# A change to a kernel

A Trainium2 kernel in raw Bass. Each change is traced through the code before it is run; then its result is given, and at the end why.

## The inputs

From the reference program:

~~~python
D_MODEL = 1024
BATCH = 1
SEQ = 256
DEPTH = 1
HEAD_DIM = 64
ROT_DIM = HEAD_DIM // 4
ROPE_THETA = 500000.0
NORM_EPS = 1e-6
NEG_INF = -1e30
BIG = 1e30
A_HEADS = 8
A_BLOCK = 256
A_TOPK = 3
A_QBLOCK = 64
B_HEADS = 8
B_KV_HEADS = 2
B_GROUP = B_HEADS // B_KV_HEADS
CMP_LEN = 32
CMP_STRIDE = 16
CMP_HIDDEN = 256
SLC_BLOCK = 64
SLC_TOPN = 16
WINDOW = 512
B_QBLOCK = 64
PEER_HEADS = 8
PEER_NKEYS = 128
PEER_N = PEER_NKEYS * PEER_NKEYS
PEER_QDIM = 256
PEER_HALF = PEER_QDIM // 2
PEER_TOPK = 16
PEER_CHUNK = 128
A_WIDTH = A_HEADS * HEAD_DIM
B_WIDTH = B_HEADS * HEAD_DIM
B_KV_WIDTH = B_KV_HEADS * HEAD_DIM
N_BRANCH = 2
IN_COLS = 3 * A_WIDTH + B_WIDTH + 6 * B_KV_WIDTH + 3 * B_HEADS + N_BRANCH * D_MODEL
DEPTH_2 = 2
N_MIXERS = 2
N_ATTN_LAYERS = (DEPTH_2 + 1) // 2
N_POOL_LAYERS = DEPTH_2 // 2
GRID_W = 64
EPS = 1e-6
N_HEADS = D_MODEL // HEAD_DIM
N_KV_HEADS = 4
GQA_GROUP = N_HEADS // N_KV_HEADS
Q_BLOCK = 128
ROPE_THETA_2 = 10000.0
ROPE_PAIRS = HEAD_DIM // 4
def setup_inputs(seed=0):
    out = dict(first_inputs(seed))
    for name, value in second_inputs(seed + 1).items():
        if name != "x":
            out[name + "_2"] = value
    return out
def setup_inputs(seed=0):
    import zlib
    import numpy as np
    out = dict(_drawn_inputs(seed))
    spreads = {}
    factors = {'b_merge': 2.994,
     'a_q_g': 4.592,
     'a_k_g': 3.921,
     'b_q_g': 3.898,
     'b_kc_g': 6.066,
     'b_ks_g': 5.519,
     'b_kw_g': 5.397,
     'cmp_pos_k': 4.72,
     'cmp_k_b1': 8.0,
     'cmp_k_b2': 8.0,
     'cmp_v_b1': 5.614,
     'cmp_v_b2': 3.386,
     'attn_norm_2': 4.946,
     'attn_q_gain_2': 8.0,
     'attn_k_gain_2': 7.574,
     'xattn_norm_2': 7.773,
     'mem_norm_2': 5.405,
     'ffn_conv_b_2': 3.004}
    for name, (base, spread) in spreads.items():
        noise = np.random.default_rng([zlib.crc32(name.encode()), seed]).standard_normal(out[name].shape)
        drawn = base * np.exp(spread * noise) if base else spread * noise
        out[name] = __import__('jax').numpy.asarray(drawn.astype(out[name].dtype))
    for name, factor in factors.items():
        out[name] = (out[name] * factor).astype(out[name].dtype)
    return out
~~~

## The kernel

This version passes the check below. Parts that the changes do not touch are left out, as marked.

~~~python
from contextlib import ExitStack
import numpy as np
import concourse.bass as bass
from concourse import mybir
F32 = mybir.dt.float32
F32R = mybir.dt.float32r
U32 = mybir.dt.uint32
BF16 = mybir.dt.bfloat16
ALU = mybir.AluOpType
ACT = mybir.ActivationFunctionType
AXX = mybir.AxisListType.X
P = 128
S = 256
T = S // P
D = 1024
KD = D // P
# ... lines 17 to 28 left out
N_CMP = (S - CMP_LEN) // CMP_STRIDE + 1
PEER_HEADS, NKEYS, TOPK = 8, 128, 16
# ... lines 31 to 36 left out
POOL_WINDOWS = (2, 4, 8, 16)
GRID_W = 64
UNIT_COLS = 1024
# ... lines 40 to 45 stand in the diff
def weight_units():
    out = [("win", n, q) for n in range(N_WIN) for q in range(4)] + [("mg", c) for c in range(8)]
    out += [("cmp", kv, q) for kv in range(2) for q in range(4)] + [("mg", c) for c in range(8, 16)]
    out += [("up", f) for f in range(KD)] + [("out", k) for k in range(KD)] + [("wq", c) for c in range(16)]
    out += [("xk", 0, c) for c in range(KD)] + [("xv", 0, k) for k in range(KD)]
    out += [("xk", 1, c) for c in range(KD)]
    out += [("qkv", n, q) for n in range(3) for q in range(4)]
    out += [("xv", 1, k) for k in range(KD)]
    for i in range(DEPTH2):
        out += [("wo", k) for k in range(KD)] if i == 0 else [("pool", g) for g in range(2)]
        out += [("xq", i, c) for c in range(KD)] + [("xo", i, k) for k in range(KD)]
        out += [("ffu", i, c) for c in range(2 * NF)] + [("ffd", i, k) for k in range(NF)]
    return out
UNITS = weight_units()
UNIT = {name: n for n, name in enumerate(UNITS)}
# ... lines 61 to 66 stand in the diff
    out += [(("mg", g), "a") for g in range(4)]
    out += [(("hid", kv), "d") for kv in range(2)] + [(("mg", 4), "a")]
    out += [(("hidT", kv), "d") for kv in range(2)] + [(("mg", 5), "a")]
    out += [(("c2", kv), "d") for kv in range(2)] + [(("mg", 6), "a")]
    out += [(("kcT",), "d"), (("mg", 7), "a")]
    out += [(("qkt", m), "a") for m in range(7)]
    out += [(("scmp", g), "d") for g in range(KV_HEADS)] + [(("ya", p), "d") for p in range(4)]
    out += [(("pct", m), "a") for m in range(4)] + [(("yb", r), "d") for r in range(4)]
# ... lines 75 to 81 stand in the diff
        if i == 0:
            out += [(("qkt2", m), "a") for m in range(5)] + [(("y2", p), "d") for p in range(8)]
# ... lines 84 to 89 left out
GROUP = {name: q for q, (name, _) in enumerate(GROUPS)}
# ... lines 91 to 93 left out
    return who, sum(1 for _, w in GROUPS[:q + 1] if w == who)
NORMS = ["norm1", "mem", "norm2", "attn", "x0", "ffn0", "pool", "x1", "ffn1", "final"]
TURNS = ["norm1", "norm2", "mem0", "mem1", "attn", "x0", "ffn0", "x1", "ffn1"]
GAINS_OF = TURNS + ["pool"]
# ... lines 98 to 100 left out
    def __init__(self, at=0):
        self.at = at
# ... lines 103 to 105 left out
SM = Columns()
IDENT, EPSC, GAINS, IOTA = SM.take(P), SM.take(1), SM.take(len(GAINS_OF) * KD), SM.take(NKEYS)
# ... lines 108 to 114 left out
def block_stack(nc: bass.Bass, x, mem, weights, expert_u, expert_v, small, layer1, band, wide_gains, out):
    with ExitStack() as ctx:
        def sb(name, shape, dt=F32):
            return ctx.enter_context(nc.sbuf_tensor(name, shape, dt))
        def sem(name):
            return ctx.enter_context(nc.semaphore(name))
        smalls = sb("smalls", [P, SM.at])
# ... lines 122 to 130 stand in the diff
        ident = smalls[:, IDENT]
        iota = smalls[:, IOTA]
        eps = smalls[:, EPSC]
        gains = smalls[:, GAINS].rearrange("p (n k) -> p n k", k=KD)
        conv = smalls[:, CONV].rearrange("p (i f c) -> p i f c", i=DEPTH2, c=4)
        pkeys = smalls[:, PKEYS].rearrange("p (h n) -> p h n", h=2)
        rope1 = smalls[:, ROPE1].rearrange("p (c t j) -> p c t j", c=2, t=T)
        rope2 = smalls[:, ROPE2].rearrange("p (c t a j) -> p c t a j", c=2, t=T, a=2)
        def tensor(scope, name, *dims, dt=F32):
            return scope.enter_context(nc.sbuf_tensor(name, [P, *dims], dt))
# ... lines 141 to 147 left out
        def f32(ap):
            return ap.bitcast(F32)
# ... lines 150 to 168 left out
        c.at = 20 * S
        rtmp1 = area(attn1, c, 4, T, N_NORMED, 8)
        c.at = 20 * S
        blocks = area(attn1, c, 2, 16, 2, N_CMP)
        c.at = 20 * S + 2048
# ... lines 174 to 199 left out
        choice = ExitStack()
        Hp = tensor(choice, "Hp", T, D)
        memN = tensor(choice, "memN", T, D)
        memT = tensor(choice, "memT", 2, KD, S, dt=F32R)
# ... lines 204 to 218 left out
        i16b = area(pick, c, TOPK * T * PEER_HEADS, dt=BF16).rearrange("p (j s t h) -> p j s t h", j=TOPK, s=2, t=T)
        onehot16 = pq[:, :, :].rearrange("p a t -> p (a t)").bitcast(BF16).rearrange("p (j n) -> p j n", j=TOPK)
# ... lines 221 to 226 stand in the diff
        run = ExitStack()
        gates = tensor(run, "gates", NKEYS, S)
# ... lines 229 to 234 stand in the diff
        H2 = tensor(second, "H2", T, D)
        kv_in = tensor(second, "kv_in", 2, 2048)
        kxT = kv_in[:, 0, :].rearrange("p (k s) -> p k s", k=KD)
# ... lines 238 to 241 left out
        inner = ExitStack()
        oT = tensor(inner, "oT", 2, KD, S, dt=F32R)
# ... lines 244 to 269 left out
        def sb_raw(u):
            slot = u % RAW
            if u < FIRST2:
                return raw0[:, slot, :] if slot < 4 else raw1a[:, slot - 4, :]
            return raw1b[:, slot, :] if slot < 4 else raw0[:, slot - 4, :]
        in_x, in_x2 = [sem(f"in_x{t}") for t in range(T)], sem("in_x_again")
        in_small, in_more, in_layer1 = sem("in_small"), sem("in_more"), sem("in_layer1")
        in_mem, in_band, in_wide, in_kv = sem("in_mem"), sem("in_band"), sem("in_wide"), sem("in_kv")
        w_landed = [sem(f"w_landed{s}") for s in range(RAW)]
        w_hi, w_freed = sem("w_hi_made"), sem("w_freed")
        w_lo_even, w_lo_odd, w_lo_choice = sem("w_lo_by_vector"), sem("w_lo_by_pool"), sem("w_lo_even_by_pool")
        u_landed = [sem(f"u_landed{s}") for s in range(2)]
        v_landed = [sem(f"v_landed{s}") for s in range(2)]
# ... lines 283 to 288 stand in the diff
        norm_a, norm_d = sem("norm_hi_by_scalar"), sem("norm_lo_by_vector")
        wide_done, wide_out = sem("wide_done"), sem("wide_out")
        head_sq, head_sum, head_root, head_done = sem("head_sq"), sem("head_sum"), sem("head_root"), sem("head_done")
        pads = sem("key_pads_zeroed")
        gate3_done, blocks_done, merged_done = sem("gate3_done"), sem("blocks_done"), sem("merged_done")
        cmp_gelu, cmp_sum, cmp_root = sem("cmp_gelu"), sem("cmp_sum"), sem("cmp_root")
        cmp_key, cmp_less, cmp_exp, cmp_prob = sem("cmp_key"), sem("cmp_less"), sem("cmp_exp"), sem("cmp_prob")
# ... lines 296 to 302 stand in the diff
        conv_a, conv_d, conv_s, conv_m = sem("conv_mid"), sem("conv_sum"), sem("conv_silu"), sem("conv_mul")
        pool_hi, pool_lo = sem("pool_hi"), sem("pool_lo")
        pool_done, final_h = sem("pool_done"), sem("final_h")
        chain = sem("vector_chain")
        stored = [sem(f"stored{n}") for n in range(2 * T)]
        def bank(name):
            return PS[4 + GROUP[name] % RING]
        def wait_full(eng, name):
            eng.wait_ge(bank_full, sum(1 for n, _ in GROUPS[:GROUP[name] + 1] if n[0] not in ("ya", "yb", "y2", "yx")))
        def wait_freed(eng, name):
            who, count = freed(GROUP[name])
            eng.wait_ge(bank_freed[who], count)
        def wait_wide(eng, name):
            eng.wait_ge(wide_out, 4 * (WIDE.index(name) + 1))
        def wait_wide_done(eng, name, t):
            eng.wait_ge(wide_done, T * WIDE.index(name) + t + 1)
        def lo_made(u):
            if u % 2:
                return w_lo_odd, u // 2 + 1
            if CHOICE <= u < FIRST2:
                return w_lo_choice, (u - CHOICE) // 2 + 1
# ... lines 324 to 330 stand in the diff
                wait_wide_done(eng, "peer", T - 1)
        def wait_first_units_used(eng):
            for u in (CHOICE - 2, FIRST2 - 2, FIRST2 - 1):
                eng.wait_ge(*lo_made(u))
# ... lines 335 to 402 left out
        USES = {
# ... lines 404 to 420 left out
        def _(sp):
            def load(n, u):
                sp.dma_start(sb_raw(u), weights[n]).then_inc(w_landed[u % RAW], 16)
            def load_turns(n0, n1):
                with sp.Fori(n0 // RAW, n1 // RAW) as i:
                    for s in range(RAW):
                        made, count = lo_made(n0 + s - RAW)
                        sp.wait_ge(made, i * (RAW // 2) + (count - n0 // 2))
                        load(i * RAW + s, n0 + s)
# ... lines 430 to 433 left out
            sp.dma_start(smalls[:, SMALL1:], small[:, SMALL1:]).then_inc(in_more, 16)
            sp.dma_start(consts1, layer1).then_inc(in_layer1, 16)
            for u in range(4, RAW):
# ... lines 437 to 461 stand in the diff
            sp.wait_ge(x_parked, 16)
            sp.wait_ge(m_parked, 16)
            for i in range(PRELOAD, NKEYS // 2):
                n = i - PRELOAD
                for s in range(2):
                    experts(i * 2 + s, s)
                if n == 0:
                    sp.wait_ge(a_mul, 2 * PRELOAD - 4)
                if n < 4:
                    load(FIRST2 + n, FIRST2 + n)
                elif n < 6:
                    sp.dma_start(X2[:, n - 4, :], park[0][:, (n - 4) * D:(n - 3) * D]).then_inc(in_x2, 16)
                elif n < 10:
                    sp.dma_start(memT2_flat[:, (n - 6) * 1024:(n - 5) * 1024],
# ... lines 476 to 482 stand in the diff
            def load_units(u0, u1):
                for u in range(u0, u1):
                    sp.wait_ge(*lo_made(u - RAW))
                    load(u, u)
            n = FIRST2 + RAW
# ... lines 488 to 508 left out
        def _(pe):
            state = {"frees": 0}
            def mm(out, lhsT, rhs, start, stop, **kw):
                ins = pe.matmul(out, lhsT, rhs, start=start, stop=stop, **kw)
                if state["frees"]:
                    ins.then_inc(w_freed, 1)
                    state["frees"] = 0
                return ins
# ... lines 517 to 520 left out
            def weights_of(*name):
                u = UNIT[name]
                pe.wait_ge(*lo_made(u))
# ... lines 524 to 527 left out
            def open_bank(name):
                q = GROUP[name]
                if q >= RING:
                    wait_freed(pe, GROUPS[q - RING][0])
                return PS[4 + q % RING]
            def turn(name, H):
                for t in range(T):
                    pe.wait_ge(norm_h, T * NORMS.index("mem" if name[:3] == "mem" else name) + t + 1)
                    for b in range(4):
                        for k in range(2):
                            c = 2 * b + k
                            ins = pe.transpose(PS[b][:, (k * T + t) * P:(k * T + t + 1) * P],
                                               H[:, t, c * P:(c + 1) * P], ident)
                        if t == T - 1:
                            ins.then_inc(norm_t, 1)
# ... lines 543 to 602 left out
            def attention(use):
                jobs, _, Pb, Tb = USES[use]
# ... lines 605 to 682 left out
            for kv in range(2):
# ... lines 684 to 689 left out
                ins.then_inc(bank_full, 1)
# ... lines 691 to 695 left out
            ins.then_inc(bank_full, 1)
            merge_gates([7])
            pe.wait_ge(head_done, 4)
            for m in range(7):
# ... lines 700 to 704 left out
                ins.then_inc(bank_full, 1)
            wait_freed(pe, ("qkt", 3))
            wait_freed(pe, ("kcT",))
            for h in range(B_HEADS):
# ... lines 709 to 714 left out
                if r == 3:
                    ins.then_inc(bank_full, 1)
# ... lines 717 to 720 left out
            for f in range(KD):
# ... lines 722 to 727 left out
                ins.then_inc(bank_full, 1)
            wide("out", ("out",), merged, KD, lambda k: pe.wait_ge(merged_done, k + 1))
            turn("norm2", Hp)
            pe.wait_ge(in_more, 16)
            for m in range(8):
                hp, t = m // 2, m % 2
                if t == 0:
                    feature_groups(("pq",), ("wq",), range(2 * hp, 2 * hp + 2), HT, "norm2")
                b = open_bank(("sc", m))
                wait_freed(pe, ("pq", 2 * hp + 1))
# ... lines 738 to 777 stand in the diff
                    if stop and t:
# ... lines 779 to 795 stand in the diff
            times_v(NKEYS - 1, 1, stop=True)
            pe.wait_ge(in_memT, 64)
            def mem_keys(gs):
                for g in gs:
                    pe.wait_ge(wide_out, 4 * WIDE.index("peer") + GROUP["xk", 1, g] % RING + 1)
                    feature_groups(("xk", 1), ("xk", 1), [g], oT)
            mem_keys(range(2))
            turn("attn", H2)
# ... lines 804 to 806 left out
            for m in range(5):
# ... lines 808 to 813 left out
                ins.then_inc(bank_full, 1)
# ... lines 815 to 818 left out
            wide("wo", ("wo",), oT, KD, lambda k: wait_freed(pe, ("y2", k)))
            for i in range(DEPTH2):
                if i:
                    pe.wait_ge(norm_h, 2 * (NORMS.index("pool") + 1))
                    pe.wait_ge(in_band, 16)
                    for g in range(4):
# ... lines 825 to 829 left out
                        ins.then_inc(bank_full, 1)
                    def maps(t, g2, w):
# ... lines 832 to 838 left out
                        ins.then_inc(bank_full, 1)
# ... lines 840 to 854 left out
                wide(f"xo{i}", ("xo", i), oT, KD, lambda k: wait_freed(pe, ("yx", i, k // 2)))
# ... lines 856 to 859 left out
        def _(pool):
            def lo_turn(i, n0, slots):
                for s in slots:
                    pool.wait_ge(w_hi, i * RAW + (s + 1))
                    pool.tensor_tensor(wsplit[:, s % NSPLIT, 1, :], sb_raw(n0 + s), f32(wsplit[:, s % NSPLIT, 0, :]),
                                       ALU.subtract).then_inc(lo_made(n0 + s)[0], 1)
# ... lines 866 to 868 left out
            with pool.Fori(CHOICE // RAW, FIRST2 // RAW) as i:
                lo_turn(i, CHOICE, range(RAW))
            wait_first_units_used(pool)
            wait_freed(pool, ("et", 2))
            for g in range(S // 4):
                if g >= 2:
                    pool.wait_ge(hot_full, g - 1)
# ... lines 876 to 882 stand in the diff
                        .then_inc(u_lo, 1)
            turns = len(UNITS) // RAW
            with pool.Fori(FIRST2 // RAW, turns) as i:
                lo_turn(i, FIRST2, odd)
            lo_turn(turns, FIRST2, range(1, len(UNITS) % RAW, 2))
        @block.scalar
        def _(act):
            split, limit = [0], [FIRST2]
            def split_to(u1):
                for u in range(split[0], min(u1, limit[0])):
                    act.wait_ge(w_landed[u % RAW], 16 * (u // RAW + 1))
                    if FIRST2 <= u < FIRST2 + NSPLIT:
                        wait_expert_slot(act, u)
                    elif u >= NSPLIT:
                        act.wait_ge(w_freed, u - NSPLIT + 1)
                    act.activation(wsplit[:, u % NSPLIT, 0, :], sb_raw(u), ACT.Copy).then_inc(w_hi, 1)
                    split[0] = u + 1
            def full(name):
                split_to(units_to(name) + 3)
                wait_full(act, name)
            def norm_sums(name, src, H, ready):
# ... lines 904 to 908 left out
                for t in range(T):
                    ready(t)
                    act.activation(H[:, t, :], src[:, t, :], ACT.Square, accum_out=stat[:, t:t + 1]).then_inc(norm_sq, 1)
# ... lines 912 to 914 left out
            def after_wide(name):
                return lambda t: act.wait_ge(wide_out, 4 * WIDE.index(name) + 2 * (t + 1))
            def norm_out(name, dst):
                i, n = TURNS.index(name), GAINS_OF.index(name)
                for b in range(4):
                    act.wait_ge(norm_t, 4 * i + b + 1)
                    for c in (2 * b, 2 * b + 1):
                        act.activation(dst[:, 0, c, :], PS[b][:, (c % 2) * S:(c % 2 + 1) * S], ACT.Copy,
                                       scale=gains[:, n, c:c + 1]).then_inc(norm_a, 1)
            def copy_bank(name, dst, width=512, rows=P, scale=1.0):
                full(name)
                src = bank(name)[0:rows, 0:width]
                if len(dst.shape) == 3:
                    src = src.rearrange("p (a b) -> p a b", a=dst.shape[1])
                act.activation(dst, src, ACT.Copy, scale=scale).then_inc(bank_freed["a"], 1)
            def copy_keys(name, dst):
                full(name)
                src = bank(name)[:, :].rearrange("p (a b) -> p a b", a=2)
                act.activation(dst[0:HD, 0:4:2, :], src[0:HD], ACT.Copy)
                act.activation(dst[HD:P, 1:4:2, :], src[HD:P], ACT.Copy).then_inc(bank_freed["a"], 1)
# ... lines 935 to 940 left out
            def attention(use):
                jobs, Sb, Pb, Tb = USES[use]
                j0, n = JOBS[use], len(jobs)
                for step in range(n + 2):
                    if step < n:
# ... lines 946 to 949 left out
                        for t in range(T):
                            w = seen(use, t)
                            src = Sb[:, j % 2, t, 0:w] if Sb is not None else PS[j % 2][:, t * S:(t + 1) * S]
                            ins = act.activation(Pb[:, j % 3, t, 0:w], src, ACT.Exp, bias=att[:, 0, j % 4, t:t + 1],
                                                 scale=1.0 if Sb is None else -1.0, accum_out=att[:, 1, j % 4, t:t + 1])
# ... lines 955 to 966 left out
            act.dma_start(smalls[:, 0:SMALL1], small[:, 0:SMALL1]).then_inc(in_small, 16)
# ... lines 968 to 971 left out
            for n in range(N_WIN):
# ... lines 973 to 975 left out
                ins.then_inc(bank_freed["a"], 1)
# ... lines 977 to 982 left out
            def merge_gates(gs):
                for g in gs:
# ... lines 985 to 989 left out
                    ins.then_inc(bank_freed["a"], 1)
            merge_gates(range(4))
            split_to(units_to(("hid", 1)) + 3)
            for kv in range(2):
                wait_freed(act, ("hid", kv))
                act.activation(hid[0:2 * N_CMP, kv, :], hid[0:2 * N_CMP, kv, :], ACT.Gelu_apprx_tanh).then_inc(cmp_gelu, 1)
# ... lines 996 to 999 left out
            act.activation(cst[0:N_CMP, 1, :], cst[0:N_CMP, 0, :], ACT.Sqrt, bias=eps[0:N_CMP], scale=1.0 / HD).then_inc(cmp_root, 1)
# ... lines 1001 to 1011 left out
            act.wait_ge(merged_done, KD)
            act.dma_start(memN[:, :, :], mem.rearrange(tokens_first, p=P)).then_inc(in_mem, 16)
            split_to(UNIT["out", 4])
            norm_sums("mem", memN, Hp, lambda t: act.wait_ge(in_mem, 16))
            split_to(units_to(("out",)) + 2)
            norm_sums("norm2", X1, Hp, after_wide("out"))
# ... lines 1018 to 1030 stand in the diff
            act.dma_start(park[1], kout[:, :, :].rearrange("p k s -> p (k s)")).then_inc(k_parked, 16)
            split_to(FIRST2)
            for t in range(T):
                wait_wide_done(act, "xv0", t)
                for h in range(2):
                    act.activation(Hp[:, t, h * 512:(h + 1) * 512], PS[2 * t + h][:, :], ACT.Copy).then_inc(wide_out, 1)
# ... lines 1037 to 1042 stand in the diff
            act.wait_ge(x_parked, 16)
            act.wait_ge(k_parked, 16)
            act.wait_ge(m_parked, 16)
# ... lines 1046 to 1078 stand in the diff
            split_to(FIRST2 + 2)
            norm_sums("attn", X2, H2, after_wide("peer"))
            split_to(FIRST2 + 4)
            def mem_keys(gs):
                for g in gs:
                    copy_bank(("xk", 1, g), kout2[:, 2 * g:2 * g + 2, :])
            mem_keys(range(2))
            norm_out("attn", HT)
            mem_keys(range(2, 4))
            wait_freed(act, ("xk", 1, 3))
# ... lines 1089 to 1093 left out
            for t in range(T):
                wait_wide_done(act, "xv1", t)
                for h in range(2):
                    act.activation(H2[:, t, h * 512:(h + 1) * 512], PS[2 * t + h][:, :], ACT.Copy).then_inc(wide_out, 1)
# ... lines 1098 to 1107 left out
            for i in range(DEPTH2):
                if i:
                    norm_sums("pool", X2, H2, after_wide("ffd0"))
                    split_to(UNIT["pool", 0] + 3)
                    for g in range(4):
                        full(("pm", g))
                        for c in range(2):
                            ct = 2 * g + c
                            ins = act.activation(oT[:, 0, ct, :], bank(("pm", g))[:, c * S:(c + 1) * S], ACT.Copy,
                                                 scale=gains[:, GAINS_OF.index("pool"), ct:ct + 1])
# ... lines 1118 to 1150 left out
        def _(dve):
# ... lines 1152 to 1159 left out
            def full(name):
                split_to(units_to(name) + 3)
                wait_full(dve, name)
# ... lines 1163 to 1174 left out
            def norm_out(name, dst):
                split_to(units_of_turn(name))
                i, n = TURNS.index(name), GAINS_OF.index(name)
                for b in range(4):
                    dve.wait_ge(norm_a, KD * i + 2 * b + 2)
                    for c in (2 * b, 2 * b + 1):
                        dve.scalar_tensor_tensor(out=dst[:, 1, c, :], in0=PS[b][:, (c % 2) * S:(c % 2 + 1) * S],
                                                 scalar=gains[:, n, c:c + 1], in1=f32(dst[:, 0, c, :]), op0=ALU.mult,
                                                 op1=ALU.subtract).then_inc(norm_d, 1)
# ... lines 1184 to 1293 left out
            for kv in range(2):
                full(("win2", kv))
                for g in range(KV_HEADS):
                    for kh in range(2):
                        src = bank(("win2", kv))[:, g * P + 8 * kh:g * P + 8 * kh + 8 * N_CMP]
# ... lines 1299 to 1331 left out
            for g in range(KV_HEADS):
                full(("scmp", g))
                src = bank(("scmp", g))[:, 0:4 * T * 16].rearrange("p (r t n) -> p r t n", r=4, t=T)[:, :, :, w]
# ... lines 1335 to 1407 left out
            for m in range(8):
                wait_freed(dve, ("sc", m))
                t = m % 2
# ... lines 1411 to 1417 stand in the diff
                for rows_i, width, to in cand_rows(cand[:, t]):
                    n = rows_i.stop - rows_i.start
                    ins = dve.tensor_tensor(to, v16[:, t, :, 0, rows_i].unsqueeze(3).to_broadcast([P, PEER_HEADS, n, width]),
                                            v16[:, t, :, 1, 0:width].unsqueeze(2).to_broadcast([P, PEER_HEADS, n, width]), ALU.add)
# ... lines 1422 to 1435 left out
            dve.tensor_tensor(tvk[:, :, :, :], by_rank(tv[:, :, :, :]),
                              gsum[:, 1, :, :].unsqueeze(2).to_broadcast([P, T, TOPK, PEER_HEADS]), ALU.mult).then_inc(ex_done, 1)
            wait_first_units_used(dve)
# ... lines 1439 to 1468 stand in the diff
            weigh(NKEYS - 2, 0)
            v_second_part(NKEYS - 1, 1)
            weigh(NKEYS - 1, 1)
            split[0], limit[0] = FIRST2, len(UNITS)
            split_to(FIRST2 + 1)
            dve.wait_ge(in_x2, 32)
            for t in range(T):
                wait_wide_done(dve, "peer", t)
                for h in range(2):
                    o = X2[:, t, h * 512:(h + 1) * 512]
                    dve.tensor_tensor(o, o, PS[4 + 2 * t + h][:, :], ALU.add).then_inc(wide_out, 1)
# ... lines 1480 to 1494 left out
            for i in range(DEPTH2):
                if i:
                    norm_scale("pool", X2, H2)
                    for g in range(4):
                        dve.wait_ge(pool_hi, g + 1)
                        for c in range(2):
                            ct = 2 * g + c
                            ins = dve.scalar_tensor_tensor(
                                out=oT[:, 1, ct, :], in0=bank(("pm", g))[:, c * S:(c + 1) * S],
                                scalar=gains[:, GAINS_OF.index("pool"), ct:ct + 1], in1=f32(oT[:, 0, ct, :]),
                                op0=ALU.mult, op1=ALU.subtract).then_inc(pool_lo, 1)
                        dve.wait_ge(pool_lo, 2 * g + 2)
                        dve.sem_inc(bank_freed["d"], 1)
                    dve.wait_ge(in_wide, 16)
                    for t in range(T):
                        for g2 in range(2):
# ... lines 1511 to 1513 left out
                            dve.tensor_tensor(tmp, bank(("py", t, g2))[:, :], wideg[:, 0, cols],
                                              ALU.mult).then_inc(bank_freed["d"], 1)
# ... lines 1516 to 1564 left out
def rows(w, n, k):
    full = np.zeros((w.shape[0], n), np.float32)
# ... lines 1567 to 1570 left out
    at = np.cumsum([0, 512, 512, 512, 512, 128, 128, 128, 128, 128, 128, 24])
# ... lines 1572 to 1603 left out
def tables():
# ... lines 1605 to 1612 left out
    tokens = np.arange(S)
# ... lines 1614 to 1627 left out
def lay_out(a):
# ... lines 1629 to 1633 left out
    gains = [gain_of[n] for n in GAINS_OF]
# ... lines 1635 to 1667 left out
~~~

## The check

Each version is built for the chip and then run in the instruction-level simulator with its race detector on. The run must end, and the outputs must be finite and agree with the reference within bounds. A version can fail by a data race, a semaphore race, a deadlock, NaN or inf, wrong values, a read of memory that it has not written, or a refusal by the build. The simulator fills memory that was never written with NaN and refuses most reads of bytes that still belong to an earlier tile.

## Change 1, to the kernel above

~~~diff
--- before.py
+++ after.py
@@ -40,6 +40,7 @@
 RAW = 8
 NSPLIT = 4
 BEGIN = 2
+SCALED = 2
 POOL_TOKEN = 3
 CAND_ROWS = ((0, 1, TOPK), (1, 3, 8), (4, 4, 4), (8, 8, 1))
 N_CAND = sum(n * width for _, n, width in CAND_ROWS)
@@ -61,6 +62,8 @@
 CHOICE = UNIT[("wq", 0)]
 FIRST2 = UNIT[("xk", 1, 0)]
 PRELOAD = 48
+EARLY, BEFORE = 16, 8
+STEP_GROUPS = 60
 def bank_groups():
     out = [(("win", n, t), "da"[t]) for n in range(N_WIN) for t in range(T)]
     out += [(("win2", kv), "d") for kv in range(2)]
@@ -75,7 +78,8 @@
     out += [(("up", f), "d") for f in range(KD)]
     for hp in range(4):
         out += [(("pq", g), "a") for g in (2 * hp, 2 * hp + 1)] + [(("sc", m), "a") for m in (2 * hp, 2 * hp + 1)]
-    out += [(("xk", 0, g), "a") for g in range(4)] + [(("et", m), "a") for m in range(3)]
+    out += [(("xk", 0, g), "a") for g in range(4)] + [(("ua", e), "a") for e in range(BEFORE)]
+    out += [(("et", m), "a") for m in range(3)] + [(("ua", e), "a") for e in range(BEFORE, EARLY)]
     out += [(("xk", 1, g), "a") for g in range(4)]
     out += [(("qkv", n, t), "da"[t]) for n in range(3) for t in range(T)]
     for i in range(DEPTH2):
@@ -122,9 +126,16 @@
         stat = sb("stat", [P, 8])
         att = sb("att", [P, 3, 4, T])
         HT = sb("HT", [P, 2, KD, S], F32R)
+        early = ExitStack()
+        early_a = early.enter_context(nc.sbuf_tensor("early_a", [P, EARLY, S], F32))
+        early_u = early.enter_context(nc.sbuf_tensor("early_u", [P, 2, UNIT_COLS], F32))
+        hT32_moved = early.enter_context(nc.sbuf_tensor("hT32_moved", [P, KD, S], F32))
+        early.close()
         wsplit = sb("wsplit", [P, NSPLIT, 2, UNIT_COLS], F32R)
         root_table = sb("root_table", [P, 1])
         act_e = sb("act_e", [P, 2, S])
+        first_v = early.enter_context(nc.sbuf_tensor("first_v", [P, UNIT_COLS], F32))
+        early.close()
         wexp = sb("wexp", [P, 2, 2, S], F32R)
         raw0 = sb("raw0", [P, 4, UNIT_COLS])
         PS = [ctx.enter_context(nc.psum_tensor(f"bank{b}", [P, 512], F32)) for b in range(8)]
@@ -221,6 +232,7 @@
         ex = area(pick, c, 2, T, TOPK * PEER_HEADS)
         tvk = area(pick, c, T, TOPK, PEER_HEADS)
         gsum = area(pick, c, 2, T, PEER_HEADS)
+        hT32 = tensor(choice, "hT32", KD, S)
         memT_flat = f32(memT[:, :, :, :]).rearrange("p a k s -> p a (k s)")
         choice.close()
         first.close()
@@ -229,6 +241,17 @@
         run.close()
         eT = raw0[:, 1, 0:3 * S].rearrange("p (k t) -> p k t", k=3)
         hots = raw0[:, 2:4, :].rearrange("p b (w j n) -> p b w j n", w=2, j=4)
+        ones = act_e[:, :, :].rearrange("p b (j n) -> p b j n", j=SCALED)
+        def early_raw(e):
+            if e < BEFORE:
+                return sb_raw(e), e, 1
+            buffers = [(raw0[:, 0, :], 0), (early_u[:, 0, :], BEFORE), (early_u[:, 1, :], BEFORE + 1)]
+            at, n = buffers[(e - BEFORE) % 3]
+            return at, n, (e - BEFORE) // 3 + (2 if n == 0 else 1)
+        def v_raw(e):
+            if e == 0:
+                return first_v[:, :]
+            return raw0[:, 0, :] if e == 1 else raw0[:, 2 + e % 2, :]
         second = ctx.enter_context(ExitStack())
         raw1b = tensor(second, "raw1b", 4, UNIT_COLS)
         X2 = tensor(second, "X2", T, D)
@@ -283,6 +306,8 @@
         u_hi, u_lo, v_hi, v_lo = sem("u_hi_made"), sem("u_lo_made"), sem("v_hi_made"), sem("v_lo_made")
         x_parked, k_parked, v_parked = sem("x_parked"), sem("k_parked"), [sem(f"v_parked{t}") for t in range(T)]
         m_parked, in_memT = sem("memT_parked"), sem("in_memT")
+        hT_made, hT_moved = sem("hT_made"), sem("hT_moved")
+        early_landed = [sem(f"early_landed{n}") for n in range(BEFORE + 2)]
         bank_full = sem("bank_full")
         bank_freed = {"a": sem("bank_freed_by_scalar"), "d": sem("bank_freed_by_vector")}
         norm_sq, norm_root, norm_h, norm_t = sem("norm_sq"), sem("norm_root"), sem("norm_h"), sem("norm_t")
@@ -296,7 +321,8 @@
         s_full, s_max, s_exp, s_prob = sem("scores_full"), sem("scores_max"), sem("scores_exp"), sem("scores_prob")
         t_full, t_out, y_full = sem("probsT_full"), sem("probsT_out"), sem("y_full")
         gate_less, gate_exp, ex_done = sem("gate_less"), sem("gate_exp"), sem("experts_done")
-        hot_by_d, hot_by_p = sem("hot_by_vector"), sem("hot_by_pool")
+        hot_by_d, hot_by_p, hot_by_a = sem("hot_by_vector"), sem("hot_by_pool"), sem("hot_by_scalar")
+        ones_made = sem("ones_made")
         hot_full, hot_out = sem("hot_full"), sem("hot_out")
         a_full, a_gelu, a_mul, a_hi = sem("a_full"), sem("a_gelu"), sem("a_times_gates"), sem("a_hi_made")
         a_w, a_v = sem("a_weighted"), sem("a_times_v")
@@ -324,7 +350,7 @@
             return w_lo_even, u // 2 + 1 - (0 if u < CHOICE else (FIRST2 - CHOICE) // 2)
         def wait_expert_slot(eng, u):
             if u - FIRST2 < 2:
-                eng.wait_ge(a_full, NKEYS - 1 + u - FIRST2)
+                eng.wait_ge(a_full, NKEYS - 1 - EARLY + u - FIRST2)
             elif u - FIRST2 == 2:
                 eng.wait_ge(a_v, BEGIN + NKEYS - 1)
             else:
@@ -437,25 +463,47 @@
                 load(u, u)
             load_turns(RAW, CHOICE + RAW)
             load_turns(CHOICE + RAW, FIRST2)
+            def load_early(e):
+                at, n, _ = early_raw(e)
+                sp.dma_start(at, expert_u[e]).then_inc(early_landed[n], 16)
+            for e in range(BEFORE):
+                sp.wait_ge(*lo_made(FIRST2 - RAW + e))
+                load_early(e)
             for t in range(T):
                 sp.wait_ge(wide_out, 4 * WIDE.index("xv0") + 2 * (t + 1))
                 sp.dma_start(park[2][:, t * D:(t + 1) * D], Hp[:, t, :]).then_inc(v_parked[t], 16)
-            wait_first_units_used(sp)
-            sp.dma_start(raw0[:, 0, :], expert_u[0]).then_inc(u_landed[0], 16)
             sp.wait_ge(norm_d, KD * (TURNS.index("mem1") + 1))
             sp.dma_start(park[5:7].rearrange("w p d -> p w d"), memT_flat).then_inc(m_parked, 16)
+            sp.wait_ge(w_freed, FIRST2)
+            wait_full(sp, ("ua", 0))
+            for e in range(BEFORE, EARLY):
+                if e >= BEFORE + 3:
+                    wait_full(sp, ("ua", e - 3))
+                load_early(e)
+            sp.dma_start(v_raw(0), expert_v[0]).then_inc(v_landed[0], 16)
+            wait_full(sp, ("ua", EARLY - 2))
+            sp.dma_start(v_raw(1), expert_v[1]).then_inc(v_landed[1], 16)
+            def load_u(e):
+                sp.dma_start(raw0[:, e % 2, :], expert_u[e]).then_inc(u_landed[e % 2], 16)
+            def load_v(e):
+                sp.dma_start(v_raw(e), expert_v[e]).then_inc(v_landed[e % 2], 16)
             sp.wait_ge(hot_full, S // 4)
-            sp.dma_start(raw0[:, 2, :], expert_v[0]).then_inc(v_landed[0], 16)
-            sp.dma_start(raw0[:, 1, :], expert_u[1]).then_inc(u_landed[1], 16)
-            sp.dma_start(raw0[:, 3, :], expert_v[1]).then_inc(v_landed[1], 16)
+            load_v(2)
+            load_v(3)
+            load_u(EARLY + 1)
+            sp.wait_ge(v_lo, 2)
+            load_u(EARLY)
+            for e in range(4, EARLY + 2):
+                sp.wait_ge(v_lo, e - 1)
+                load_v(e)
             def experts(e, s):
-                sp.wait_ge(u_lo, e - 1)
-                sp.dma_start(raw0[:, s, :], expert_u[e]).then_inc(u_landed[s], 16)
+                sp.wait_ge(u_lo, e - 1 - EARLY)
+                load_u(e)
                 sp.wait_ge(v_lo, e - 1)
-                sp.dma_start(raw0[:, 2 + s, :], expert_v[e]).then_inc(v_landed[s], 16)
-            with sp.Fori(1, PRELOAD) as i:
+                load_v(e)
+            with sp.Fori(EARLY // 2 + 1, PRELOAD) as i:
                 for s in range(2):
-                    sp.wait_ge(u_lo, i * 2 + (s - 1))
+                    sp.wait_ge(u_lo, i * 2 + (s - 1 - EARLY))
                     sp.dma_start(raw0[:, s, :], expert_u[i * 2 + s]).then_inc(u_landed[s], 16)
                     sp.wait_ge(v_lo, i * 2 + (s - 1))
                     sp.dma_start(raw0[:, 2 + s, :], expert_v[i * 2 + s]).then_inc(v_landed[s], 16)
@@ -476,7 +524,7 @@
                                  park[5 + (n - 6) // 2][:, (n - 6) % 2 * 1024:(n - 6) % 2 * 1024 + 1024]).then_inc(in_memT, 16)
             for s in range(4):
                 if s < 2:
-                    sp.wait_ge(u_lo, NKEYS - 1 + s)
+                    sp.wait_ge(u_lo, NKEYS - 1 - EARLY + s)
                 else:
                     sp.wait_ge(v_lo, NKEYS - 1 + s - 2)
                 load(FIRST2 + 4 + s, FIRST2 + 4 + s)
@@ -738,40 +786,59 @@
                 for s in range(4):
                     ins = mm(b[:, s * P:(s + 1) * P], pq[:, 4 * hp + s, tok(t)], pkeys[:, s % 2, :], True, True)
                 ins.then_inc(bank_full, 1)
-            turn("mem0", memN)
+                if m == 3:
+                    pe.wait_ge(hT_made, 1)
+                    turn("mem0", memN)
             feature_groups(("xk", 0), ("xk", 0), range(4), memT, "mem0")
             wide("xv0", ("xv", 0), memT, KD, lambda k: None)
             wait_wide(pe, "xv0")
             turn("mem1", memN)
+            def early_step(e, k):
+                at, n, turn_of = early_raw(e)
+                if k == 0:
+                    pe.wait_ge(early_landed[n], 16 * turn_of)
+                    state["bank"] = open_bank(("ua", e))
+                tokens = hT32 if e < BEFORE else hT32_moved
+                ins = mm(state["bank"][:, 0:S], at[:, k * NKEYS:(k + 1) * NKEYS], tokens[:, k, :], k == 0, k == KD - 1)
+                if k == KD - 1:
+                    ins.then_inc(bank_full, 1)
+            state["frees"] = True
+            for e in range(BEFORE):
+                for k in range(KD):
+                    early_step(e, k)
             pe.wait_ge(ex_done, 1)
             for m in range(3):
                 b = open_bank(("et", m))
                 for t in range(T):
                     src = ex[:, m, t, :] if m < 2 else tvk[:, t, :, :].rearrange("p k h -> p (k h)")
                     ins = pe.transpose(b[:, tok(t)], src, ident)
-                    if m == t == 0:
-                        ins.then_inc(w_freed, 1)
                 ins.then_inc(bank_full, 1)
             for g in range(S // 4):
                 pe.wait_ge(hot_by_d, g + 1)
                 if g >= 2:
                     pe.wait_ge(hot_out, g - 1)
                 for j in range(4):
+                    if j == 0:
+                        pe.wait_ge(hot_by_a, g + 1)
                     if j == POOL_TOKEN:
                         pe.wait_ge(hot_by_p, g + 1)
                     ins = pe.matmul(PS[g % 2][:, j:512:4], hots[:, g % 2, 0, j, :], hots[:, g % 2, 1, j, :],
                                     start=True, stop=True)
                 ins.then_inc(hot_full, 1)
-            pe.wait_ge(hot_out, S // 4)
+                for n in range((EARLY - BEFORE) * KD):
+                    if n * STEP_GROUPS // ((EARLY - BEFORE) * KD) == g:
+                        if n == 0:
+                            pe.wait_ge(hT_moved, 1)
+                        early_step(BEFORE + n // KD, n % KD)
             def times_u(e, s):
-                pe.wait_ge(u_lo, e + 1)
-                if not isinstance(e, int) or e >= 2:
-                    pe.wait_ge(a_gelu, e - 1)
+                pe.wait_ge(u_lo, e + (1 - EARLY))
+                if not isinstance(e, int) or e >= EARLY + 2:
+                    pe.wait_ge(a_gelu, e - (1 + EARLY))
                 w = tiles_of(lambda part: wsplit[:, s, part, :], k=KD)
                 for k in range(KD):
                     ins = mm3(PS[s][:, 0:S], lambda a: w(a)[:, k, :], lambda b: HT[:, b, k, :], k == 0, k == KD - 1)
                 ins.then_inc(a_full, 1)
-            def times_v(e, s, stop=False):
+            def times_v(e, s, stop=False, start=False):
                 pe.wait_ge(v_lo, e + 1)
                 pe.wait_ge(a_w, e + (1 + BEGIN))
                 for t in range(T):
@@ -779,17 +846,18 @@
                         ins.then_inc(wide_done, 1)
                     for h in range(2):
                         ins = mm3(PS[4 + 2 * t + h][:, :], lambda a: wexp[:, s, a, tok(t)],
-                                  lambda b: wsplit[:, 2 + s, b, h * 512:(h + 1) * 512], False, stop, skip_group_check=True)
+                                  lambda b: wsplit[:, 2 + s, b, h * 512:(h + 1) * 512], start, stop, skip_group_check=True)
                 ins.then_inc(wide_done if stop else a_v, 1)
-            pe.wait_ge(a_w, BEGIN)
-            for b in range(4):
-                ins = pe.matmul(PS[4 + b][:, :], act_e[:, 0, 0:P], smalls[:, 0:512], start=True, stop=False,
-                                skip_group_check=True)
-            ins.then_inc(a_v, BEGIN)
-            times_u(0, 0)
-            times_u(1, 1)
-            times_v(0, 0)
-            with pe.Fori(1, NKEYS // 2) as i:
+            wait_freed(pe, ("ua", EARLY - 1))
+            pe.sem_inc(a_v, BEGIN)
+            for e in range(EARLY - 1):
+                times_v(e, e % 2, start=e == 0)
+            pe.wait_ge(hot_out, S // 4)
+            times_u(EARLY, 0)
+            times_v(EARLY - 1, 1)
+            times_u(EARLY + 1, 1)
+            times_v(EARLY, 0)
+            with pe.Fori(EARLY // 2 + 1, NKEYS // 2) as i:
                 for s in range(2):
                     times_u(i * 2 + s, s)
                     times_v(i * 2 + (s - 1), 1 - s)
@@ -876,7 +944,7 @@
                 n = 4 * g + POOL_TOKEN
                 pool.tensor_scalar(hots[:, g % 2, 1, POOL_TOKEN, :], iota, eT[:, 1, n:n + 1], eT[:, 2, n:n + 1],
                                    ALU.is_equal, ALU.mult).then_inc(hot_by_p, 1)
-            with pool.Fori(0, NKEYS // 2) as i:
+            with pool.Fori(0, (NKEYS - EARLY) // 2) as i:
                 for s in range(2):
                     pool.wait_ge(u_hi, i * 2 + (s + 1))
                     pool.tensor_tensor(wsplit[:, s, 1, :], raw0[:, s, :], f32(wsplit[:, s, 0, :]), ALU.subtract)\
@@ -1018,13 +1086,18 @@
             split_to(units_to(("out",)) + 3)
             act.dma_start(park[0], X1[:, :, :].rearrange("p t d -> p (t d)")).then_inc(x_parked, 16)
             norm_out("norm2", HT)
+            for c in range(KD):
+                n = GAINS_OF.index("norm2")
+                ins = act.activation(hT32[:, c, :], PS[c // 2][:, (c % 2) * S:(c % 2 + 1) * S], ACT.Copy, scale=gains[:, n, c:c + 1])
+            ins.then_inc(hT_made, 1)
             for m in range(8):
                 hp, t = m // 2, m % 2
+                if m == 4:
+                    norm_out("mem0", memT)
                 if t == 0:
                     for g in (2 * hp, 2 * hp + 1):
                         copy_bank(("pq", g), pq[:, 2 * g:2 * g + 2, :])
                 copy_bank(("sc", m), sc[:, t, 2 * hp:2 * hp + 2, :, :].rearrange("p h s n -> p (h s n)"))
-            norm_out("mem0", memT)
             for g in range(4):
                 copy_bank(("xk", 0, g), kout[:, 2 * g:2 * g + 2, :])
             wait_freed(act, ("xk", 0, 3))
@@ -1037,6 +1110,14 @@
             norm_out("mem1", memT)
             act.wait_ge(gate_less, 1)
             act.activation(tv[:, :, :, :], tv[:, :, :, :], ACT.Exp).then_inc(gate_exp, 1)
+            act.wait_ge(w_freed, FIRST2)
+            act.wait_ge(hT_made, 1)
+            act.activation(hT32_moved[:, :, :], hT32[:, :, :], ACT.Copy).then_inc(hT_moved, 1)
+            def early_gelu(e):
+                full(("ua", e))
+                act.activation(early_a[:, e, :], bank(("ua", e))[:, 0:S], ACT.Gelu_apprx_tanh).then_inc(bank_freed["a"], 1)
+            for e in range(BEFORE):
+                early_gelu(e)
             wait_first_units_used(act)
             for m in range(3):
                 copy_bank(("et", m), eT[:, m, :], S)
@@ -1046,33 +1127,52 @@
             for t in range(T):
                 act.wait_ge(v_parked[t], 16)
             wait_freed(act, ("et", 2))
+            def scale_ones(g):
+                act.wait_ge(ones_made, g + 1)
+                if g >= 2:
+                    act.wait_ge(hot_full, g - 1)
+                for j in range(SCALED):
+                    n = 4 * g + j
+                    ins = act.activation(hots[:, g % 2, 1, j, :], ones[:, g % 2, j, :], ACT.Copy, scale=eT[:, 2, n:n + 1])
+                ins.then_inc(hot_by_a, 1)
+            scale_ones(0)
             for g in range(S // 4):
+                if g + 1 < S // 4:
+                    scale_ones(g + 1)
                 act.wait_ge(hot_full, g + 1)
                 act.activation(gates[:, :, 4 * g:4 * g + 4], PS[g % 2][:, :].rearrange("p (i t) -> p i t", t=4),
                                ACT.Copy).then_inc(hot_out, 1)
+                for e in range(BEFORE, EARLY):
+                    if ((e - BEFORE + 1) * KD - 1) * STEP_GROUPS // ((EARLY - BEFORE) * KD) + 1 == g:
+                        early_gelu(e)
             act.wait_ge(hot_out, S // 4)
-            def first_part(e, s, landed, turn, used, count, place, made):
-                act.wait_ge(landed[s], turn)
-                if count is not None:
-                    act.wait_ge(used, count)
-                act.activation(wsplit[:, place + s, 0, :], raw0[:, place + s, :], ACT.Copy).then_inc(made, 1)
+            def first_part(landed, turn, used, count, made, slot, src):
+                act.wait_ge(landed, turn)
+                act.wait_ge(used, count)
+                act.activation(wsplit[:, slot, 0, :], src, ACT.Copy).then_inc(made, 1)
             def gelu(e, s):
-                act.wait_ge(a_full, e + 1)
+                act.wait_ge(a_full, e + (1 - EARLY))
                 act.wait_ge(a_w, e + (BEGIN - 1))
                 act.activation(act_e[:, s, :], PS[s][:, 0:S], ACT.Gelu_apprx_tanh).then_inc(a_gelu, 1)
             act.wait_ge(w_freed, FIRST2)
-            first_part(0, 0, u_landed, 16, a_full, None, 0, u_hi)
-            first_part(0, 0, v_landed, 16, a_v, None, 2, v_hi)
-            first_part(1, 1, u_landed, 16, a_full, None, 0, u_hi)
-            act.wait_ge(a_v, BEGIN)
-            with act.Fori(0, NKEYS // 2 - 1) as i:
+            wait_full(act, ("ua", EARLY - 1))
+            for e in range(2):
+                act.wait_ge(v_landed[e], 16)
+                act.activation(wsplit[:, 2 + e, 0, :], v_raw(e), ACT.Copy).then_inc(v_hi, 1)
+            for e in range(2, EARLY + 1):
+                first_part(v_landed[e % 2], 16 * (e // 2 + 1), a_v, BEGIN + e - 1, v_hi, 2 + e % 2, v_raw(e))
+                if e == EARLY // 2 + 2:
+                    first_part(u_landed[0], 16, a_mul, EARLY // 2, u_hi, 0, raw0[:, 0, :])
+            first_part(u_landed[1], 16, a_mul, EARLY, u_hi, 1, raw0[:, 1, :])
+            with act.Fori(EARLY // 2, NKEYS // 2 - 1) as i:
                 for s in range(2):
                     e = i * 2 + s
                     gelu(e, s)
-                    first_part(e + 2, s, u_landed, i * 16 + 32, a_full, i * 2 + (s + 1), 0, u_hi)
-                    first_part(e + 1, 1 - s, v_landed, i * 16 + (16 if s == 0 else 32), a_v, i * 2 + (s + BEGIN), 2, v_hi)
+                    first_part(u_landed[s], i * 16 + (32 - 8 * EARLY), a_full, i * 2 + (s + 1 - EARLY), u_hi, s, raw0[:, s, :])
+                    first_part(v_landed[1 - s], i * 16 + (16 if s == 0 else 32), a_v, i * 2 + (s + BEGIN), v_hi, 3 - s,
+                               raw0[:, 3 - s, :])
             gelu(NKEYS - 2, 0)
-            first_part(NKEYS - 1, 1, v_landed, 8 * NKEYS, a_v, NKEYS - 2 + BEGIN, 2, v_hi)
+            first_part(v_landed[1], 8 * NKEYS, a_v, NKEYS - 2 + BEGIN, v_hi, 3, raw0[:, 3, :])
             limit[0] = len(UNITS)
             split_to(FIRST2 + 1)
             gelu(NKEYS - 1, 1)
@@ -1411,7 +1511,7 @@
                 for h in range(2 * (m // 2), 2 * (m // 2) + 2):
                     for s in range(2):
                         ins = top16(sc[:, t, h, s, :], srep[:, s, :], v16[:, t, h, s, :], i16[:, t, h, s, :])
-                if m == 4:
+                if m == 3:
                     norm_out("mem0", memT)
             link(ins)
             for t in range(T):
@@ -1439,30 +1539,49 @@
             wait_freed(dve, ("et", 2))
             for g in range(S // 4):
                 if g >= 2:
+                    dve.wait_ge(hot_by_a, g - 1)
+                dve.tensor_tensor(ones[:, g % 2, :, :], iota.unsqueeze(1).to_broadcast([P, SCALED, NKEYS]),
+                                  eT[:, 1, 4 * g:4 * g + SCALED].unsqueeze(2).to_broadcast([P, SCALED, NKEYS]),
+                                  ALU.is_equal).then_inc(ones_made, 1)
+                if g >= 2:
                     dve.wait_ge(hot_full, g - 1)
                 dve.tensor_tensor(hots[:, g % 2, 0, :, :], iota.unsqueeze(1).to_broadcast([P, 4, NKEYS]),
                                   eT[:, 0, 4 * g:4 * g + 4].unsqueeze(2).to_broadcast([P, 4, NKEYS]), ALU.is_equal)
-                for j in range(POOL_TOKEN):
+                for j in range(SCALED, POOL_TOKEN):
                     n = 4 * g + j
                     ins = dve.tensor_scalar(hots[:, g % 2, 1, j, :], iota, eT[:, 1, n:n + 1], eT[:, 2, n:n + 1],
                                             ALU.is_equal, ALU.mult)
                 ins.then_inc(hot_by_d, 1)
-            dve.memset(act_e[:, 0, :], 0.0).then_inc(a_w, BEGIN)
+            dve.wait_ge(hot_by_a, S // 4)
+            dve.sem_inc(a_w, BEGIN)
             def v_second_part(e, s):
                 dve.wait_ge(v_hi, e + 1)
-                dve.tensor_tensor(wsplit[:, 2 + s, 1, :], raw0[:, 2 + s, :], f32(wsplit[:, 2 + s, 0, :]),
+                src = v_raw(e) if isinstance(e, int) else raw0[:, 2 + s, :]
+                dve.tensor_tensor(wsplit[:, 2 + s, 1, :], src, f32(wsplit[:, 2 + s, 0, :]),
                                   ALU.subtract).then_inc(v_lo, 1)
             def weigh(e, s):
-                dve.wait_ge(a_gelu, e + 1)
+                if isinstance(e, int) and e < EARLY:
+                    wait_freed(dve, ("ua", e))
+                    dve.wait_ge(hot_out, S // 4)
+                    a = early_a[:, e:e + 1, :]
+                    if e >= 2:
+                        dve.wait_ge(a_w, e + (BEGIN - 1))
+                else:
+                    dve.wait_ge(a_gelu, e + (1 - EARLY))
+                    a = act_e[:, s, :].unsqueeze(1)
                 dve.wait_ge(a_v, e + (BEGIN - 1))
                 g = gates[:, bass.ds(e, 1), :] if not isinstance(e, int) else gates[:, e:e + 1, :]
-                dve.tensor_tensor(act_e[:, s, :].unsqueeze(1), act_e[:, s, :].unsqueeze(1), g, ALU.mult).then_inc(a_mul, 1)
+                dve.tensor_tensor(act_e[:, s, :].unsqueeze(1), a, g, ALU.mult).then_inc(a_mul, 1)
                 dve.wait_ge(a_mul, e + 1)
                 dve.tensor_copy(wexp[:, s, 0, :], act_e[:, s, :]).then_inc(a_hi, 1)
                 dve.wait_ge(a_hi, e + 1)
                 dve.tensor_tensor(wexp[:, s, 1, :], act_e[:, s, :], f32(wexp[:, s, 0, :]), ALU.subtract).then_inc(a_w, 1)
             v_second_part(0, 0)
-            with dve.Fori(0, NKEYS // 2 - 1) as i:
+            dve.wait_ge(v_lo, 1)
+            for e in range(EARLY):
+                weigh(e, e % 2)
+                v_second_part(e + 1, 1 - e % 2)
+            with dve.Fori(EARLY // 2, NKEYS // 2 - 1) as i:
                 for s in range(2):
                     weigh(i * 2 + s, s)
                     v_second_part(i * 2 + (s + 1), 1 - s)
~~~

### Trace

1. Hunks in order.
- Constants SCALED, EARLY=16, BEFORE=8, STEP_GROUPS=60.
- 16 new bank groups ("ua", e): eight before "et", eight after.
- Overlays: early_a, early_u, hT32_moved, first_v.
- hT32 in `choice`; `ones`, `early_raw` and `v_raw` views.
- Semaphores hT_made, hT_moved, early_landed[10], hot_by_a, ones_made.
- Sync: early u loads, then v loads on v_landed[0/1], u loads shifted by EARLY.
- Tensor: turn mem0 moved to m==3, early steps, times_v with start.
- Pool: shorter Fori.
- Scalar: hT32 copies, early gelus, scale_ones, new split order.
- Vector: mem0 at m==3, ones, weigh from early_a.

2. Overlay bytes per partition. early_a is 16\*256\*4 = 16384, early_u 8192, hT32_moved 8192: 32768 in all. wsplit is 4\*2\*1024\*4 = 32768. If the closed scope's bytes are handed out again, early_a lies on slots 0 and 1, early_u on slot 2, hT32_moved on slot 3. first_v is 4096 and wexp is 2\*2\*256\*4 = 4096, the same bytes. Who still uses wsplit when these are written? Sync runs `sp.wait_ge(w_freed, FIRST2)` before `load_early(8)`, and scalar runs the same wait before hT32_moved and the early gelus. The last increment comes from the first early matmul through `state["frees"] = True`, replacing the one removed from the et transpose. These overlays close at entry.

3. Overlays at exit. Slot 0 (early_a 0 to 7) is overwritten by u_hi after `a_mul, EARLY // 2` = 8 weighs, slot 1 after a_mul 16. Slots 2 and 3 are overwritten after `wait_full(act, ("ua", EARLY - 1))`. wexp is first written after `dve.wait_ge(v_lo, 1)`, and the vector subtraction behind that count follows v_hi, so both readers of first_v are done. Closed.

4. early_raw. e=0..7 use sb_raw slots 0..7, each load behind lo_made of a unit eight back. e=8, 11, 14 use raw0 slot 0 with turns 2, 3, 4 on early_landed[0]; e=9, 12, 15 give turns 1, 2, 3 on [8]; e=10, 13 give 1, 2 on [9]. Load 8 waits for ua 0 full and load 11 for ua 8 full, so the previous load on each semaphore has been waited for by the tensor queue before the next is issued. Closed.

5. Ring and counts. Sixteen groups are added, so bank numbers modulo 4 of later groups stay put. Issue order ua 0..7, et, ua 8..15 equals the list. In the hot loop, n=0..63 goes to group n\*60//64, last g=59. Scalar does early_gelu(8) at g = 7\*60//64+1 = 7 and early_gelu(15) at g = 63\*60//64+1 = 60. Each follows the tensor step by one group, so no cycle appears. `wait_freed(pe, ("ua", EARLY - 1))` precedes times_v into banks 4 to 7. times_u(16) into bank 0 comes after hot_out 64.

6. hT32 reads. Scalar reads banks 0..3 again after norm_out("norm2"), while vector's norm_out may be reading the same banks after norm_a. No printed wait orders the scalar re-read against vector's reads. Both are reads, so no bytes are at stake as a plain race, but the Trainium skill's PSUM page says that ScalarE and VectorE reads of one bank and quadrant collide. By rate vector trails scalar by about one bank, so an overlap in time is possible rather than certain. It remains a minor suspicion of a bank conflict. The tensor queue overwrites those banks only after hT_made and, in m==3, after the first pq products of norm2.

7. Hots. Vector writes ones[g%2] after hot_by_a >= g-1, scalar scales after ones_made >= g+1 and hot_full >= g-1, and the tensor queue waits for hot_by_a >= g+1. At g=0, 31 and 63 each wait names work already issued. `dve.wait_ge(hot_by_a, S // 4)` guards act_e before weigh. Closed.

8. Peer pipeline. a_v starts at 2 by `pe.sem_inc(a_v, BEGIN)`, a_w at 2. weigh(2) needs a_v 3, which is times_v(0). times_v(0) needs v_lo 1 and a_w 3, which weigh(0) brings. times_u(16) needs u_lo 1, from the u_hi issued at e=10 after a_mul 8. Scalar's v part at e=10 needs a_v 11, that is times_v(8), which needs only v parts 0..8. No cycle. start=True on each of the four banks at e=0 replaces the zeroing matmuls.

9. v loads. Which loads share a semaphore, and is the earlier one known to have landed when the later is issued? Sync issues:
- `sp.dma_start(v_raw(0), expert_v[0]).then_inc(v_landed[0], 16)` after load_early(15);
- `sp.dma_start(v_raw(1), expert_v[1]).then_inc(v_landed[1], 16)` after ua 14 full;
- then `sp.wait_ge(hot_full, S // 4)`, `load_v(2)` and `load_v(3)`, which add 16 to v_landed[0] and v_landed[1].

Readers of these semaphores are scalar only: `act.wait_ge(v_landed[e], 16)` for e=0, 1, placed after `act.wait_ge(hot_out, S // 4)`. Later, e=2 waits 16\*(2//2+1) = 32.

10. Does hot_full 64 imply that v load 0 landed? hot_full comes from tensor matmuls whose waits are hot_by_a, hot_by_d, hot_by_p, hot_out, early_landed and hT_moved, plus bank releases. None depends on v_landed; scalar reaches its first v_landed wait only after the last hot_out, which follows the last hot_full. Thus load 2 is issued with load 0 possibly in flight on v_landed[0], and load 3 likewise with load 1 on v_landed[1]. Both raise a count that a `>= 16` wait is to read as "the first load landed".

11. Could queue order rescue it? All are on the sync queue, but the Trainium skill's DMA page says completion is not FIFO per issuing engine, and that two DMAs in flight sharing one semaphore can satisfy a wait with the later one's increments. The destinations differ (first_v against raw0 slot 2), so no buffer dependence orders them either. Later loads are safe: load 4 waits for v_lo 3, so load 2 has been consumed; load 5 waits for v_lo 4. Likewise u loads 17 and 16 use different semaphores, and load 18 waits for u_lo 1. The gap is exactly loads 2 and 3: their destinations are free at hot_full 64, but their semaphores still await a reader.

12. Weighing. The structural fault is in step 9: the wait v_landed >= 16 can be met by increments of two different transfers. It holds on every schedule as a missing ordering, though in time load 0 would normally have landed long before. The values would then be right, but a race detector working from ordering should report it. The bank re-read of step 6 is met earlier but is only read against read and only possible. The forecast is a semaphore race on v_landed[0] or v_landed[1].

Verdict before the run: it fails with a semaphore race (chance of passing: 17 in 100).

### Result

The version failed with a data race.

~~~text
PsumBankConflict: PSUM bank conflict (core 0): Activation READ(bank0) and the earlier DVE READ(bank0) both use PSUM bank 0, partitions 0-31, and nothing orders them: the earlier instruction is DVE instruction #357 and engine Activation is only synchronized with DVE instructions through #355.
Prior Instruction I-12102 : DVE TensorScalarPtr out=[dt.float32r@HT_set+2304:[[4096, 128], [1, 256]]] in=[dt.float32@bank0_set+256:[[512, 128], [1, 256]], dt.float32@smalls_set+138:[[1569, 128], [1, 1]], dt.float32@HT_set+256:[[4096, 128], [1, 256]]] op0=AluOpType.mult reverse0=False op1=AluOpType.subtract reverse1=False apply_transpose=False is_tensor_scalar_addr=False is_scalar_tensor_tensor=True is_tensor_tensor_scan=False negate_second_output=False  update:S[norm_lo_by_vector]++1
Current Instruction I-9592 : ACT Activation out=[dt.float32@hT32_set:[[2048, 128], [1, 256]]] in=[dt.float32@bank0_set:[[512, 128], [1, 256]], 0, dt.float32@smalls_set+137:[[1569, 128], [1, 1]], 0] func=ActivationFunctionType.Copy 
~~~

## Trying a fix

Step 6 found this. DVE `#357` is vector's `norm_out("norm2")`, reading `bank0` from column 256 into `HT`; Activation `I-9592` is the first added `hT32` copy, re-reading `bank0`, with scalar ordered only through `#355`. Copying `hT32` before `norm_a` is raised orders both reads. The semaphore fault of steps 9 and 10 needs waits on both first landings.

~~~diff
--- before.py
+++ after.py
@@ -489,5 +489,7 @@
                 sp.dma_start(v_raw(e), expert_v[e]).then_inc(v_landed[e % 2], 16)
             sp.wait_ge(hot_full, S // 4)
+            sp.wait_ge(v_landed[0], 16)
             load_v(2)
+            sp.wait_ge(v_landed[1], 16)
             load_v(3)
             load_u(EARLY + 1)
@@ -1086,9 +1088,10 @@
             split_to(units_to(("out",)) + 3)
             act.dma_start(park[0], X1[:, :, :].rearrange("p t d -> p (t d)")).then_inc(x_parked, 16)
-            norm_out("norm2", HT)
+            act.wait_ge(norm_t, 4 * (TURNS.index("norm2") + 1))
             for c in range(KD):
                 n = GAINS_OF.index("norm2")
                 ins = act.activation(hT32[:, c, :], PS[c // 2][:, (c % 2) * S:(c % 2 + 1) * S], ACT.Copy, scale=gains[:, n, c:c + 1])
             ins.then_inc(hT_made, 1)
+            norm_out("norm2", HT)
             for m in range(8):
                 hp, t = m // 2, m % 2
~~~

Vector reads each bank only after `norm_a`, which scalar now raises after all eight `hT32` reads. The `norm_t` wait for 8 keeps the old start condition and adds no wait on vector, so no cycle. The `pq` release still follows `norm_out("norm2")` before the mem0 turn. Loads 2 and 3 now follow the increments counted by the first waits. The main risk is a further fault, hidden so far, in the overlays or the moved mem0 turn. Chance of passing: 76 in 100.

The patched version passed the check.

The run confirms that the patched version passes, not on a chip, where it was not run. The `hT32` reorder cures the bank conflict; it gives up an early start, since `norm_out("norm2", HT)` now follows all four transposed banks and eight added copies. So the `norm_t` wait for 8 does not keep the start condition of `norm_out`, whose first read needed only the first bank, a count of 5. The two `v_landed` waits supply a missing order and hold sync's queue until loads 0 and 1 land; neither hunk was tested alone.

## Why change 1 failed

The deciding rule is the Trainium skill's PSUM page's: ScalarE and VectorE accesses to one bank and quadrant must not fall together, reads included, so an order has to keep them apart. Before the change scalar read each bank of this turn only in `norm_out`, and vector's read waited for that through `norm_a`. On trn2 such reads measured `PSUM_COLLISION` and mostly wrong data; a chip is harmed if they overlap in time. For `v_landed`, an uncounted increment is safe only when ordered after the wait or after the counted increments.

The trace in hindsight. Step 6 found the pair and let it go: "Both are reads, so no bytes are at stake as a plain race", and it "remains a minor suspicion". The page it cited says such reads raise the error and mostly return wrong data, and the check's result counts this bank conflict as a data race. "By rate vector trails scalar by about one bank" is a timing guess, not an ordering. Between vector's reads and the hT32 loop there was no order, neither by a wait on `norm_d` nor by placing the loop before `norm_a`, and step 6 had itself said that no printed wait orders them.

Step 12 then used two standards: it called the missing order on v_landed a fault "on every schedule" and the equally missing order on the banks "only possible", although it placed the bank reads earlier. By its own standard the earlier one wins.

The second fault, steps 9 to 11, was not reported by the failing run, which stopped first. It is likely real: load 2's increment on v_landed[0] was ordered neither after scalar's wait nor after load 0's landing, and likewise load 3's on v_landed[1]. The patched version waits for 16 on each before the later load, but no run tested the fault alone.

To carry over. When a change makes ScalarE read a PSUM bank again that VectorE also reads, look for an order between the new read and VectorE's: a wait on VectorE's completion count before it, or the new read placed before the signal that VectorE waits for. Two reads of one bank and quadrant by different engines need an order as much as a read and a write do.
